# A change to a kernel

A Trainium2 kernel in raw Bass. Each change is traced through the code before it is run; then its result is given, and at the end why.

## The inputs

From the reference program:

~~~python
D_MODEL = 1024
BATCH = 1
SEQ = 256
DEPTH = 2
D_MIX = D_MODEL
D_CONV = D_MIX // 4
D_POOL = D_MIX // 4
D_ATTN = D_MIX // 2
N_HEADS = 4
HEAD_DIM = D_ATTN // (2 * N_HEADS)
V_DIM = 2 * HEAD_DIM
CONV_WIDTH = 31
POOL_WINDOWS = (2, 4, 8, 16)
N_POOL_GROUPS = len(POOL_WINDOWS)
POOL_GROUP_DIM = D_POOL // N_POOL_GROUPS
D_FF = 256 * ((8 * D_MODEL // 3 + 255) // 256)
D_IN = 2 * D_CONV + D_POOL + 3 * D_ATTN
Q_BLOCK = 128
NORM_EPS = 1e-6
CHUNK = 64
N_MIXERS = 2
N_A_LAYERS = (DEPTH + 1) // 2
N_B_LAYERS = DEPTH // 2
N_VRES = max(N_B_LAYERS - 1, 0)
PLE_DIM = 256
D_FF_2 = 2816
RMS_EPS = 1e-6
GMLP_BLOCK = 128
GMLP_WIDTH = 2 * D_MODEL
GMLP_GROUPS = 8
GMLP_GROUP_DIM = GMLP_WIDTH // GMLP_GROUPS
LN_EPS = 1e-5
RWKV_HEAD_DIM = 64
RWKV_HEADS = D_MODEL // RWKV_HEAD_DIM
DECAY_LORA = 64
AAA_LORA = 64
MV_LORA = 32
GATE_LORA = 160
GN_EPS = 64e-5
_drawn_inputs = setup_inputs
def setup_inputs(seed=0):
    out = dict(first_inputs(seed))
    for name, value in second_inputs(seed + 1).items():
        if name != "x":
            out[name + "_2"] = value
    return out
def setup_inputs(seed=0):
    import zlib
    import numpy as np
    out = dict(_drawn_inputs(seed))
    spreads = {}
    factors = {'conv_ln_gain': 4.245,
     'conv_ln_bias': 4.334,
     'q_norm': 3.16,
     'k_norm': 3.124,
     'attn_subln': 3.007,
     'ffn2_norm': 3.793,
     'a_b_in_2': 2.797,
     'b_k_k_2': 64.0,
     'b_a0_2': 2.678}
    for name, (base, spread) in spreads.items():
        noise = np.random.default_rng([zlib.crc32(name.encode()), seed]).standard_normal(out[name].shape)
        drawn = base * np.exp(spread * noise) if base else spread * noise
        out[name] = __import__('jax').numpy.asarray(drawn.astype(out[name].dtype))
    for name, factor in factors.items():
        out[name] = (out[name] * factor).astype(out[name].dtype)
    return out
~~~

## The kernel

This version passes the check below. Parts that the changes do not touch are left out, as marked.

~~~python
import math
from contextlib import ExitStack
import concourse.bass as bass
from concourse import mybir
F32 = mybir.dt.float32
F32R = mybir.dt.float32r
ALU = mybir.AluOpType
ACT = mybir.ActivationFunctionType
AX = mybir.AxisListType
P = 128
D = 1024
S = 256
NT = S // P
KT = D // P
# ... lines 15 to 18 left out
AHEAD = 4
BEFORE = 2
HALF = 512
# ... lines 22 to 24 left out
HD = 64
# ... lines 26 to 36 left out
        self.sem, self.base = sem, base
    def at(self, k):
        return self.base + k
class Order:
    def __init__(self, sem):
        self.sem = sem
        self.count = 0
# ... lines 44 to 49 left out
class Stage:
    def __init__(self, sync=nothing, scalar=nothing, vector=nothing, gpsimd=nothing, tensor=nothing):
        self.sync, self.scalar, self.vector, self.gpsimd, self.tensor = sync, scalar, vector, gpsimd, tensor
class Core:
    def __init__(self, nc, ctx, dram):
        self.nc = nc
        self.dram = dram
        def sb(name, shape, dt=F32):
            return ctx.enter_context(nc.sbuf_tensor(name, shape, dt))
        self.sem = lambda name: ctx.enter_context(nc.semaphore(name))
# ... lines 60 to 63 left out
        self.act_hi, self.act_lo = self.act[:, :, 0, :], self.act[:, :, 1, :]
# ... lines 65 to 71 left out
        self.work = sb("work", [P, 20, UNIT])
        self.rb = sb("rb", [P, S])
        self.small = sb("small", [P, 512])
        self.cols = sb("cols", [P, dram["cols"].shape[1]])
# ... lines 76 to 78 left out
        self.bank = [ctx.enter_context(nc.psum_tensor(f"bank{i}", [P, HALF], F32)) for i in range(8)]
# ... lines 80 to 95 left out
    def marks(self, prefix, counts):
        out = {}
        for name, k in counts.items():
            full = prefix + name
            if full not in self.counted:
                self.counted[full] = [self.sem(full), 0]
            sem, base = self.counted[full]
            out[name] = Mark(sem, base)
            self.counted[full][1] += k
        return out
# ... lines 106 to 108 left out
        first = self.first_unit
# ... lines 110 to 115 left out
    def load_unit(self, sp, n):
# ... lines 117 to 120 left out
        sp.dma_start(self.raw[:, n % RING, :], self.dram["w"][n, :, :]).then_inc(self.landed[n % RING], 16)
# ... lines 122 to 124 left out
    def split_hi(self, act, n):
        if n >= self.units:
            return
        act.wait_ge(self.landed[n % RING], 16 * (n // RING + 1))
        if n >= RING:
            act.wait_ge(self.unit_used, n - RING + 1)
        self.nc.scalar.activation(self.w_hi[:, n % RING, :], self.raw[:, n % RING, :],
                                  ACT.Copy).then_inc(self.hi_ready, 1)
    def split_lo(self, dve, n):
        if n >= self.units:
            return
        dve.wait_ge(self.hi_ready, n + 1)
        self.nc.vector.tensor_tensor(self.w_lo[:, n % RING, :], self.raw[:, n % RING, :],
                                     self.w_hi[:, n % RING, :].bitcast(F32),
                                     ALU.subtract).then_inc(self.lo_ready, 1)
# ... lines 140 to 145 left out
def unit_done(c, eng, n):
    eng.wait_ge(c.unit_used, n + 1)
def product_b(c, pe, n, out, there=None):
    unit_there(c, pe, n)
    for k in range(KT):
        if there:
            there(pe, k)
        w = slice(k * P, (k + 1) * P)
        last = three_products(c.nc, out[:, 0:S], c.w_hi[:, n % RING, w], c.w_lo[:, n % RING, w],
                              c.act_hi[:, k, :], c.act_lo[:, k, :], k == 0, k == KT - 1)
    last.then_inc(c.unit_used, 1)
def product_a(c, pe, n, k, count, outs, tile0=0, there=None, done=None):
    unit_there(c, pe, n)
    if there:
        there(pe, 2 * k + 1)
# ... lines 161 to 167 stand in the diff
                                  k == 0 and j == 0, k == count - 1 and j == 1)
        if done and k == count - 1 and t == 0:
            last.then_inc(done.sem, 1)
    last.then_inc(c.unit_used, 1)
def banks(c):
    return lambda t, h: c.bank[2 * t + h][:, :]
def start_stage(c):
    nc = c.nc
    s = c.marks("start_", {"const": 16, "cols": 16})
    def sync(sp):
        for t in range(NT):
            sp.dma_start(c.x[:, t, :], c.dram["x"][t * P:(t + 1) * P, :]).then_inc(c.x_in[t].sem, 16)
        sp.dma_start(c.const[:, :], c.dram["const"][:, :]).then_inc(s["const"].sem, 16)
        sp.dma_start(c.cols[:, :], c.dram["cols"][:, :]).then_inc(s["cols"].sem, 16)
# ... lines 182 to 186 left out
        act.wait_ge(s["cols"].sem, 16)
    def vector(dve):
        dve.wait_ge(s["cols"].sem, 16)
        dve.wait_ge(s["const"].sem, 16)
    def gpsimd(pool):
        pool.wait_ge(s["cols"].sem, 16)
        pool.wait_ge(s["const"].sem, 16)
    x_in = c.marks("start_", {"x0": 16, "x1": 16})
    c.x_in = [x_in["x0"], x_in["x1"]]
    return Stage(sync, scalar, vector, gpsimd, tensor)
class Join:
    QUADS = [(0, 0), (1, 0), (0, 1), (1, 1)]
    ROWS = [(0, 0), (0, 1), (1, 0), (1, 1)]
    PLACE = [5, 7, 5, 7, 0, 2, 0, 2]
    def __init__(self, c, gain_col, by=None, sources=None, row=None, post=None, start=False, spread=True,
# ... lines 202 to 204 left out
        self.early = row is None and not start
        self.added = self.squared = self.made_high = self.made_low = 0
        self.first_unit = None
        self.gain_col, self.by, self.sources, self.row, self.post = gain_col, by, sources, row, post
        self.start, self.spread = start, spread
        self.order = order or (self.ROWS if row is not None else self.QUADS)
        if row is not None or post is not None:
            self.gain, self.gain_number = c.next_gain()
        counts = {"turned": 4, "low": KT, "root": 2}
# ... lines 214 to 240 left out
        at = (k // 2 % 2) * S
# ... lines 242 to 249 left out
        sem, value = self.quarters[number - 1]
        eng.wait_ge(sem, value)
    def load(self, sp):
        if self.row is not None or self.post is not None:
            row = self.row if self.row is not None else self.post[0]
            sp.dma_start(self.gain, self.c.dram["rows"][row, :, :]).then_inc(self.c.row_in, 16)
# ... lines 256 to 271 left out
    def tile_there(self, pe, k):
        pe.wait_ge(self.s["low"].sem, self.s["low"].at(k + 1))
# ... lines 274 to 280 left out
    def rows_there(self, eng):
        eng.wait_ge(self.s["spread_out"].sem, self.s["spread_out"].at(1))
    def scale_there(self, eng):
        eng.wait_ge(self.s["root"].sem, self.s["root"].at(NT))
# ... lines 285 to 299 left out
    def high(self, act):
        c, s = self.c, self.s
        k = self.made_high
        self.made_high += 1
        if k % 4 == 0:
            act.wait_ge(s["turned"].sem, s["turned"].at(2 + k // 2))
        if k >= 2:
            act.wait_ge(s["low"].sem, s["low"].at(k - 1))
        self.nc.scalar.activation(c.act_hi[:, k, :], self.tile(k), ACT.Copy,
                                  scale=self.gain_of(k)).then_inc(s["high"].sem, 1)
# ... lines 310 to 319 left out
    def scalar(self, act):
# ... lines 321 to 344 left out
        if self.spread:
            act.wait_ge(s["spread"].sem, s["spread"].at(1))
            self.nc.scalar.activation(c.rb[:, :], c.bank[1][:, 0:S], ACT.Copy).then_inc(s["spread_out"].sem, 1)
# ... lines 348 to 369 left out
    def sum_parts(self, out, parts, t, eps, mean):
        self.nc.vector.scalar_tensor_tensor(out[:, t:t + 1], parts[:, 2 * t:2 * t + 1], eps,
                                            parts[:, 2 * t + 1:2 * t + 2], ALU.add, ALU.add).then_inc(mean.sem, 1)
    def add_y(self, dve):
# ... lines 374 to 384 left out
        self.nc.vector.scalar_tensor_tensor(self.x(t, h), y, by, self.x(t, h), ALU.mult,
                                            ALU.add).then_inc(s["x_new"].sem, 1)
    def low(self, dve):
        c, s = self.c, self.s
        k = self.made_low
        self.made_low += 1
        if self.plain is not None:
            if k == 0:
                self.rows_there(dve)
                dve.wait_ge(s["turned"].sem, s["turned"].at(4))
            self.nc.vector.scalar_tensor_tensor(self.plain[:, k, :], self.tile(k), self.gain_of(k), c.rb[:, :],
                                                ALU.mult, ALU.mult).then_inc(s["low"].sem, 1)
            return
        dve.wait_ge(s["high"].sem, s["high"].at(k + 1))
        self.nc.vector.scalar_tensor_tensor(c.act_lo[:, k, :], self.tile(k), self.gain_of(k),
                                            c.act_hi[:, k, :].bitcast(F32), ALU.mult,
                                            ALU.subtract).then_inc(s["low"].sem, 1)
# ... lines 402 to 449 left out
        self.c, self.nc, self.by, self.sources, self.row, self.out = c, c.nc, by, sources, row, out
# ... lines 451 to 456 left out
        sem, value = self.quarters[number - 1]
# ... lines 458 to 500 left out
    return Stage(scalar=join.scalar, vector=join.vector, gpsimd=join.gpsimd, tensor=join.tensor)
def run_stages(c, *stages):
    with c.nc.Block() as block:
        @block.sync
        def _(sp):
            for stage in stages:
                stage.sync(sp)
        @block.scalar
        def _(act):
            for stage in stages:
                stage.scalar(act)
        @block.vector
        def _(dve):
            for stage in stages:
                stage.vector(dve)
        @block.gpsimd
        def _(pool):
            for stage in stages:
                stage.gpsimd(pool)
        @block.tensor
        def _(pe):
            for stage in stages:
                stage.tensor(pe)
def ffn_stage(c, join, out):
    nc = c.nc
    count = 3 * FT
    first = join.take_units(count)
# ... lines 528 to 614 left out
                                ALU.add).then_inc(s["product"].sem, 1)
        dve.wait_ge(s["silu_scaled"].sem, value("silu_scaled", i, t + 1))
        dve.wait_ge(s["product"].sem, value("product", i, 3 * t + 1, 3))
        nc.vector.tensor_tensor(c.gated[:, p, :], c.silu_scaled[:, p, :], c.up_sum[:, p, :],
                                ALU.mult).then_inc(s["product"].sem, 1)
        dve.wait_ge(s["product"].sem, value("product", i, 3 * t + 2, 3))
        if t >= 2:
            dve.wait_ge(c.unit_used, used_value(i, 3 * (t - 2) + 4))
        nc.vector.tensor_copy(c.g_hi[:, p, :], c.gated[:, p, :]).then_inc(s["product"].sem, 1)
        dve.wait_ge(s["product"].sem, value("product", i, 3 * t + 3, 3))
# ... lines 625 to 664 left out
            pe.wait_ge(s["product"].sem, value("product", i, 3 * (t - 2) + 1, 3))
# ... lines 666 to 695 left out
def project_stage(c, tiles, tile0, out, there=None):
    per = tiles // 2
    count = 2 * per
    first = c.take_units(count)
    quad = out.s["quad"]
    out.quarters = [(quad.sem, quad.at(1)), (c.unit_used, first + per),
                    (quad.sem, quad.at(2)), (c.unit_used, first + count)]
    def sync(sp):
        c.load_units(sp, first, count)
        out.load(sp)
    def scalar(act):
        for m in range(count + BEFORE - AHEAD):
            c.split_hi(act, first + AHEAD + m)
            if m == per and out.early:
                out.first_half_scalar(act)
    def vector(dve):
        for m in range(count + BEFORE - AHEAD):
            c.split_lo(dve, first + AHEAD + m)
            if m == per and out.early:
                out.first_half_vector(dve)
    def tensor(pe):
        for h in range(2):
            for k in range(per):
                product_a(c, pe, first + h * per + k, k, per, [c.bank[h], c.bank[2 + h]], tile0,
                          there if h == 0 else None, quad)
                if h == 1 and k == 0 and out.early:
                    out.turn(pe)
                    out.turn(pe)
    return Stage(sync, scalar, vector, tensor=tensor)
def mixer_buffers(c):
    class Buffers:
        pass
    def halves(slot, at=0, width=S):
        return c.work[:, slot, at:at + 2 * width].rearrange("p (i s) -> p i s", i=2)
# ... lines 730 to 741 left out
    b.bias = b.aT
    b.centred, b.centred2 = halves(3), halves(5)
    b.std, b.var = c.work[:, 4, 0:S], c.work[:, 4, S:2 * S]
# ... lines 745 to 749 left out
def mixer_stage(c, join, layer, col, lambda_init, out):
    nc = c.nc
    b = mixer_buffers(c)
    count = 26
    first = join.take_units(count)
# ... lines 755 to 776 left out
    ms, rstd = sm[:, 0:32], sm[:, 32:64]
# ... lines 778 to 783 left out
    def at(name, k):
        return s[name].sem, s[name].at(k)
# ... lines 786 to 839 left out
    def product(pe, n, h, k):
# ... lines 841 to 940 left out
    def scalar(act):
# ... lines 942 to 945 left out
                nc.scalar.activation(b.bias[:, m, :], b.dist, ACT.Copy, scale=-slopes[m]).then_inc(s["bias"].sem, 1)
# ... lines 947 to 996 left out
        nc.scalar.activation(b.std, b.var, ACT.Sqrt).then_inc(s["ln_scalar"].sem, 1)
        c.split_hi(act, W + 8)
        act.wait_ge(*at("ln_vector", 3))
        for i in range(2):
            nc.scalar.activation(b.normed[:, i, :], b.centred[:, i, :], ACT.Silu, scale=c.cols[:, ln_col + i:ln_col + i + 1],
                                 bias=c.cols[:, ln_col + 2 + i:ln_col + 3 + i]).then_inc(s["ln_scalar"].sem, 1)
        act.wait_ge(*at("ln_scalar", 4))
        nc.scalar.activation(c.act_hi[:, CONV:CONV + 2, :], b.normed, ACT.Copy).then_inc(s["ln_scalar"].sem, 1)
        c.split_hi(act, W + 9)
    def scaled_rows(dve, dst, bank, done):
        nc.vector.tensor_tensor(dst, bank[:, 0:S], c.rb[:, :], ALU.mult).then_inc(s[done].sem, 1)
# ... lines 1008 to 1011 left out
    def make_z(dve, i):
        dve.wait_ge(*at("scaled", 2 * i + 2))
# ... lines 1014 to 1030 left out
    def sum_heads(dve, i):
# ... lines 1032 to 1034 left out
        nc.vector.tensor_scalar(part, part, 1.0 / HD, EPS, ALU.mult, ALU.add).then_inc(s["sq_sum"].sem, 1)
    def normalise(dve, i):
        dve.wait_ge(*at("rstd", i + 1))
# ... lines 1038 to 1048 left out
    def mix_probs(dve, h):
        dve.wait_ge(*at("probs", 2 * h + 2))
        two, l0, l1 = slice(2 * h, 2 * h + 2), total[:, 4 * h:4 * h + 2], total[:, 4 * h + 2:4 * h + 4]
# ... lines 1052 to 1059 left out
        last.then_inc(s["mixed"].sem, 1)
    def mean_out(dve, pair):
        dve.wait_ge(*at("o_square", 4 * pair + 4))
        four = slice(4 * pair, 4 * pair + 4)
        nc.vector.tensor_tensor(o_ms[:, four], o_ms[:, four], eps_l2[:, four], ALU.add).then_inc(s["o_mean"].sem, 1)
# ... lines 1065 to 1070 left out
    def out_low(dve, h):
        dve.wait_ge(*at("oT_hi", h + 1))
        nc.vector.scalar_tensor_tensor(c.act_lo[:, ATTN + h, :], pair_of(c.bank[head_bank[h]], 1), subg,
                                       c.act_hi[:, ATTN + h, :].bitcast(F32), ALU.mult,
                                       ALU.subtract).then_inc(s["oT_lo"].sem, 1)
    def pool_windows(dve):
        w = slice(POOL_PAD, POOL_PAD + S)
        rcnt = c.const[:, C_RCNT:C_RCNT + 2 * S].rearrange("p (i s) -> p i s", i=2)
        low, high = slice(0, 64), slice(64, 128)
# ... lines 1080 to 1093 left out
        nc.vector.tensor_tensor(b.diff, b.diff, b.upad[:, :, w], ALU.subtract).then_inc(s["diff"].sem, 1)
    def vector(dve):
# ... lines 1096 to 1100 left out
        nc.vector.tensor_reduce(lam2, lam_v.rearrange("p (i n) -> p i n", i=2), AX.X, ALU.add).then_inc(s["lam_sum"].sem, 1)
# ... lines 1102 to 1136 left out
        dve.wait_ge(*at("bias", AH))
# ... lines 1138 to 1157 left out
        c.split_lo(dve, W + 5)
# ... lines 1159 to 1166 left out
        c.split_lo(dve, W + 6)
# ... lines 1168 to 1174 left out
        c.split_lo(dve, W + 7)
# ... lines 1176 to 1179 left out
        nc.vector.tensor_tensor(b.centred, b.conv, pair_of(ln_bank, 0).unsqueeze(1).to_broadcast([P, 2, S]),
                                ALU.subtract).then_inc(s["ln_vector"].sem, 1)
        dve.wait_ge(*at("ln_tensor", 2))
        nc.vector.tensor_scalar(b.var, pair_of(ln_bank, 1), EPS, None, ALU.add).then_inc(s["ln_vector"].sem, 1)
        dve.wait_ge(*at("ln_scalar", 2))
        order.link(dve, nc.vector.reciprocal(b.std, b.std))
        nc.vector.tensor_tensor(b.centred, b.centred, b.std.unsqueeze(1).to_broadcast([P, 2, S]),
                                ALU.mult).then_inc(s["ln_vector"].sem, 1)
        c.split_lo(dve, W + 8)
        dve.wait_ge(*at("ln_scalar", 5))
        nc.vector.tensor_tensor(c.act_lo[:, CONV:CONV + 2, :], b.normed, c.act_hi[:, CONV:CONV + 2, :].bitcast(F32),
                                ALU.subtract).then_inc(s["ln_vector"].sem, 1)
        c.split_lo(dve, W + 9)
    def gpsimd(pool):
        nc.gpsimd.memset(c.work[:, 3, 0:2 * (S + 2 * PAD)], 0.0).then_inc(s["zeroed"].sem, 1)
        nc.gpsimd.memset(c.work[:, 5, 0:2 * (S + 2 * POOL_PAD)], 0.0).then_inc(s["zeroed"].sem, 1)
        for i in range(2):
            part = slice(16 * i, 16 * i + 16)
            pool.wait_ge(*at("sq_sum", i + 1))
            nc.gpsimd.tensor_tensor(rstd[:, part], ms[:, part], c.half[:, 0:16], ALU.pow).then_inc(s["rstd"].sem, 1)
        for pair in range(2):
            part = slice(4 * pair, 4 * pair + 4)
# ... lines 1202 to 1261 stand in the diff
        self.t = t
        self.r, self.a, self.k, self.b, self.v = (w[:, i + t, :] for i in (6, 4, 12, 16, 2))
        self.y = self.r
        free = [c.recur[:, i, :] for i in range(KT)]
        self.rT, self.aT, self.bT, self.kT = (
            free[i].rearrange("p (h s) -> p h s", h=PAIRS) for i in (4, 5, 6, 7))
        self.base, self.sa, self.state = free[0], free[1], free[2][:, 0:HALF]
        self.rb = w[:, 18, :].rearrange("p (g n) -> p g n", g=4)
        self.up_low, self.strict_incl = w[:, 19, 512:640], w[:, 19, 640:768]
        self.ident, self.levels = c.const[:, 640:704], c.const[:, 704:1024]
        self.solver = [Solver(w[:, i:i + 2, :]) for i in (0, 8, 10, 14)]
        self.gram_bank = [c.bank[i] for i in ((4, 5, 6, 7, 0, 1, 2, 3), (5, 6, 7, 4, 2, 3, 0, 1))[t]]
        self.turns = c.marks("mix_", {"turned": 8, "out_a": 4, "out_d": 4})
        self.solved = c.marks("mix_", {"made": 2})["made"]
# ... lines 1276 to 1287 left out
    def turn(self, c, pe, i):
        src, _, half = self.jobs[i]
# ... lines 1290 to 1295 left out
    def turn_out(self, c, eng, i):
        _, dst, half = self.jobs[i]
        turned = self.turns["turned"]
        eng.wait_ge(turned.sem, turned.at(i + 1))
        out, bank = dst[:, 4 * half:4 * half + 4, :], self.job_bank[i][:, :].rearrange("p (h s) -> p h s", h=4)
        if i % 2 == 0:
            c.nc.scalar.activation(out, bank, ACT.Copy).then_inc(self.turns["out_a"].sem, 1)
# ... lines 1303 to 1315 left out
        self.low, self.low_part, self.p1, self.kv = (part(1, i) for i in range(4))
def feature_view(units):
    return units.rearrange("p a (b s) -> p (a b) s", s=S)
def rwkv_load_stage(c):
    c.lora_in = c.single("lora_in")
    def sync(sp):
        def load(out, name):
            sp.dma_start(out, c.dram[name][:, :]).then_inc(c.lora_in.sem, 16)
# ... lines 1324 to 1329 left out
def rwkv_in_stage(c, join, mu_col, recurrence):
    nc = c.nc
    R = recurrence[0]
    hT, dx, mixed = (feature_view(c.work[:, i:i + 2, :]) for i in (4, 0, 2))
# ... lines 1334 to 1347 left out
    count = 24
    first = join.take_units(count)
# ... lines 1350 to 1361 left out
    def at(name, n):
        return s[name].sem, s[name].at(n)
# ... lines 1364 to 1369 left out
    def sync(sp):
        sp.wait_ge(join.s["gained"].sem, join.s["gained"].at(4))
        sp.dma_start(c.work[:, 18, :], c.dram["rrows"][0, :, :]).then_inc(s["rows"].sem, 16)
        sp.dma_start(c.gate_tail[96:128, :], c.dram["g2_tail"][:, :]).then_inc(c.g2_in.sem, 16)
        for m in range(count):
            c.load_unit(sp, first + RING + m)
            if m == 2:
                sp.wait_ge(*at("narrow", WA_LOW))
                sp.dma_start(c.work[:, 11, :], c.dram["rrows"][1, :, :]).then_inc(s["rows"].sem, 16)
            if m == 12:
                sp.wait_ge(*at("value", KK))
                sp.dma_start(c.work[:, 18, :], c.dram["rrows"][2, :, :]).then_inc(s["rows"].sem, 16)
                sp.wait_ge(*at("narrow_act", 3))
                sp.wait_ge(*at("wide", 2))
                sp.dma_start(c.work[:, 19, 512:768], c.dram["smask"][:, :]).then_inc(s["rows"].sem, 16)
        unit_done(c, sp, first + count - 1)
        sp.dma_start(c.recur[:, 3, :], c.dram["g2"][:, :]).then_inc(c.g2_in.sem, 16)
    def tensor(pe):
# ... lines 1388 to 1397 left out
        for m in range(count):
# ... lines 1399 to 1401 left out
            if m in (8, 10):
                pe.wait_ge(*at("low", KT + m // 2 - 3))
            if m == 16:
                pe.wait_ge(*at("decay", CHUNK_DECAY))
            if m in (16, 18):
                pe.wait_ge(*at("low", KT + 2 + m // 2 - 7))
# ... lines 1408 to 1418 left out
            if m == 3:
                pe.wait_ge(*at("wide_out", 2))
                pe.wait_ge(*at("mixed", MIX_G))
# ... lines 1422 to 1453 left out
    def k_there(pe, i):
        pe.wait_ge(*at("low", i + 1))
# ... lines 1456 to 1461 left out
    def high(act, name, tile0, h):
        act.wait_ge(*at("mixed", NEXT[name] + h + 2))
        tiles = slice(4 * h, 4 * h + 4)
        nc.scalar.activation(c.act_hi[:, tile0 + 4 * h:tile0 + 4 * h + 4, :], mixed[:, tiles, :],
                             ACT.Copy).then_inc(s["high"].sem, 1)
# ... lines 1467 to 1475 left out
    def scalar(act):
# ... lines 1477 to 1482 left out
        for i in range(KT):
            act.wait_ge(*at("mixed", i + 1))
            nc.scalar.activation(c.act_hi[:, i, :], mixed[:, i, :], ACT.Copy).then_inc(s["high"].sem, 1)
# ... lines 1486 to 1531 left out
    def mix(dst, n, lo, hi):
        for i in range(lo, hi):
            last = nc.vector.scalar_tensor_tensor(dst[:, i, :], dx[:, i, :], mu(n, i), hT[:, i, :], ALU.mult, ALU.add)
        return last
    def low(dve, name, tile0, h):
        dve.wait_ge(*at("high", NEXT[name] + h + 1))
        a, tiles = slice(tile0 + 4 * h, tile0 + 4 * h + 4), slice(4 * h, 4 * h + 4)
        nc.vector.tensor_tensor(c.act_lo[:, a, :], mixed[:, tiles, :], c.act_hi[:, a, :].bitcast(F32),
                                ALU.subtract).then_inc(s["low"].sem, 1)
# ... lines 1541 to 1551 left out
                mix(mixed, 1, i, i + 1).then_inc(s["mixed"].sem, 1)
# ... lines 1553 to 1555 left out
                                        ALU.subtract).then_inc(s["low"].sem, 1)
# ... lines 1557 to 1562 left out
                mix(xg, 5, 0, KT).then_inc(s["mixed"].sem, 1)
            if m in (2, 3):
                mix(mixed, 0, 4 * (m - 2), 4 * (m - 1)).then_inc(s["mixed"].sem, 1)
# ... lines 1566 to 1577 left out
                mix(mixed, 2, 0, 4).then_inc(s["mixed"].sem, 1)
            if m == 8:
                mix(mixed, 2, 4, 8).then_inc(s["mixed"].sem, 1)
# ... lines 1581 to 1621 left out
    return Stage(sync, scalar, vector, gpsimd, tensor), Mark(s["rows"].sem, s["rows"].at(ALL_ROWS))
def solve_stage(c, R, head):
# ... lines 1624 to 1634 left out
    bank = R.gram_bank
# ... lines 1636 to 1643 left out
    def col(q, part=0):
# ... lines 1645 to 1793 left out
    return Stage(scalar=scalar, vector=vector, gpsimd=gpsimd, tensor=tensor)
# ... lines 1795 to 1810 left out
        for first, left, done in ((0, R.aT, "sa_bank"), (2, R.rT, "y_bank")):
# ... lines 1812 to 1873 left out
        bank = c.bank[4]
        at = 96 + 2 * t + ch
# ... lines 1876 to 1920 left out
    return Stage(scalar=scalar, vector=vector, tensor=tensor)
class Head:
    def __init__(self, c, recurrence, rows):
        self.c, self.nc, self.rows = c, c.nc, rows
# ... lines 1925 to 1936 left out
        self.total, self.mean, self.var, self.rstd = ([c.small[:, i + 16 * t:i + 16 * (t + 1)] for t in range(NT)]
                                                      for i in (128, 160, 192, 224))
# ... lines 1939 to 1941 left out
    def at(self, name, n):
        return self.s[name].sem, self.s[name].at(n)
# ... lines 1944 to 1947 left out
    def sync(self, sp):
        c = self.c
        sp.wait_ge(c.step_state.sem, c.step_state.at(2))
        sp.dma_start(self.ln1, c.dram["rrows"][4, :, :]).then_inc(self.rows.sem, 16)
        sp.wait_ge(*self.at("vb", 2))
        sp.dma_start(self.ln0, c.dram["rrows"][3, :, :]).then_inc(self.rows.sem, 16)
# ... lines 1954 to 1956 left out
    def add_shift(self, dve, t):
        dve.wait_ge(self.rows.sem, self.rows.at(16))
        dve.wait_ge(*self.at("vb", 1 + 2 * t))
        self.nc.vector.tensor_tensor(self.vb[t], self.vb[t], self.ln1, ALU.add).then_inc(self.s["vb"].sem, 1)
    def sum(self, dve, t):
        dve.wait_ge(self.c.y_made.sem, self.c.y_made.at(4 + 6 * t))
        self.nc.vector.tensor_reduce(self.total[t], self.grouped(self.y[t]), AX.X, ALU.add).then_inc(self.s["stat"].sem, 1)
        dve.wait_ge(*self.at("stat", 5 * t + 1))
        self.nc.vector.tensor_scalar(self.mean[t], self.total[t], 1.0 / HD, None, ALU.mult).then_inc(self.s["stat"].sem, 1)
    def centre(self, dve, t):
        dve.wait_ge(*self.at("stat", 5 * t + 2))
        y = self.grouped(self.y[t])
        self.nc.vector.tensor_tensor(y, y, self.over(self.mean[t]), ALU.subtract).then_inc(self.s["stat"].sem, 1)
# ... lines 1970 to 1972 left out
    def variance(self, dve, t):
        dve.wait_ge(*self.at("squared", t + 1))
        self.nc.vector.tensor_reduce(self.var[t], self.grouped(self.junk[t]), AX.X, ALU.add).then_inc(
            self.s["stat"].sem, 1)
        dve.wait_ge(*self.at("stat", 5 * t + 4))
        self.nc.vector.tensor_scalar(self.var[t], self.var[t], 1.0 / HD, 64e-5, ALU.mult, ALU.add).then_inc(
            self.s["stat"].sem, 1)
    def root(self, pool, t):
        pool.wait_ge(*self.at("stat", 5 * t + 5))
        self.nc.gpsimd.tensor_tensor(self.rstd[t], self.var[t], self.c.const[:, C_HALF:C_HALF + HEADS],
                                     ALU.pow).then_inc(self.s["rstd"].sem, 1)
# ... lines 1984 to 1999 left out
        tok, cols = slice(t * P, (t + 1) * P), slice(h * HALF, (h + 1) * HALF)
# ... lines 2001 to 2007 left out
        cols = slice(h * HALF, (h + 1) * HALF)
# ... lines 2009 to 2016 left out
    def normal(self, dve, t, cols, n):
        dve.wait_ge(*self.at("rstd", t + 1))
        y = self.grouped(self.y[t][:, cols])
        heads = slice(cols.start // HD, cols.stop // HD)
        rstd = self.rstd[t][:, heads].unsqueeze(2).to_broadcast([P, heads.stop - heads.start, HD])
        self.nc.vector.tensor_tensor(y, y, rstd, ALU.mult).then_inc(self.s["z"].sem, 1)
# ... lines 2023 to 2027 left out
    def plus(self, dve, t, cols, n):
        dve.wait_ge(*self.at("z", 3 * n - 1))
        y = self.y[t][:, cols]
        self.nc.vector.tensor_tensor(y, y, self.shift[t][:, cols], ALU.add).then_inc(self.s["z"].sem, 1)
# ... lines 2032 to 2038 left out
    def high(self, act, t, k):
        tok = slice(t * P, (t + 1) * P)
        if k % 4 == 0:
            act.wait_ge(*self.at("turned", 2 if t == 0 else 3 + k // 4))
        if k >= 2:
            act.wait_ge(*self.at("low", KT * t + k - 1))
        self.nc.scalar.activation(self.c.act_hi[:, k, tok], self.tile(t, k), ACT.Copy).then_inc(self.s["high"].sem, 1)
    def low(self, dve, t, k):
        tok = slice(t * P, (t + 1) * P)
        dve.wait_ge(*self.at("high", KT * t + k + 1))
        self.nc.vector.tensor_tensor(self.c.act_lo[:, k, tok], self.tile(t, k), self.c.act_hi[:, k, tok].bitcast(F32),
                                     ALU.subtract).then_inc(self.s["low"].sem, 1)
# ... lines 2051 to 2061 left out
    def vector(self, dve):
        whole, halves = slice(0, D), (slice(0, HALF), slice(HALF, D))
# ... lines 2064 to 2080 left out
    def tile_there(self, pe, k):
        pe.wait_ge(*self.at("low", KT + k + 1))
    def stage(self):
        return Stage(self.sync, self.scalar, self.vector, self.gpsimd, self.tensor)
def ple_stages(c, join, i, out):
    nc = c.nc
    count = 10
    first = join.take_units(count)
# ... lines 2089 to 2092 left out
    def sync(sp):
        sp.dma_start(pt, c.dram["pt"][i, :, :, :]).then_inc(s["p_in"].sem, 16)
        c.load_units(sp, first, count)
        out.load(sp)
    def scalar_before(act):
        act.wait_ge(s["p_in"].sem, s["p_in"].at(16))
        nc.scalar.activation(c.act_hi[:, KT:KT + 2, :], pt, ACT.Copy).then_inc(s["p_hi"].sem, 1)
    def vector_before(dve):
        dve.wait_ge(s["p_hi"].sem, s["p_hi"].at(1))
        nc.vector.tensor_tensor(c.act_lo[:, KT:KT + 2, :], pt, c.act_hi[:, KT:KT + 2, :].bitcast(F32),
                                ALU.subtract).then_inc(s["p_lo"].sem, 1)
# ... lines 2104 to 2113 left out
    def tensor(pe):
        join.tile_there(pe, 3)
        for h in range(2):
            for k in range(4):
                product_a(c, pe, first + 2 + h * 4 + k, k, 4, [gate(0, h), gate(1, h)], 0,
                          join.tile_there if h == 0 else None)
    def scalar(act):
        for m in range(count + BEFORE - AHEAD):
            c.split_hi(act, first + AHEAD + m)
        join.scale_there(act)
        for h in range(2):
            unit_done(c, act, first + 5 + 4 * h)
            for t in range(NT):
                nc.scalar.activation(c.work[:, t, h * HALF:(h + 1) * HALF], gate(t, h)[:, :], ACT.Sigmoid,
                                     scale=join.scale[:, t:t + 1]).then_inc(s["gate"].sem, 1)
    def vector(dve):
        for m in range(count + BEFORE - AHEAD):
            c.split_lo(dve, first + AHEAD + m)
        for h in range(2):
            for t in range(NT):
                dve.wait_ge(s["gate"].sem, s["gate"].at(2 * h + t + 1))
                g = c.work[:, t, h * HALF:(h + 1) * HALF]
# ... lines 2136 to 2184 stand in the diff
                for t in range(NT):
                    last = nc.vector.scalar_tensor_tensor(
                        chunk(t, n), v_bank(t, n)[:, :], join.scale[:, t:t + 1],
                        bias[:, n * HALF:(n + 1) * HALF], ALU.mult, ALU.add)
# ... lines 2189 to 2234 stand in the diff
        stages = [start_stage(c)]
        join = Join(c, col["ffn1_norm0"], start=True)
        for l in range(DEPTH):
            lambda_init = 0.8 - 0.6 * math.exp(-0.3 * l)
            after = Join(c, col[f"mix_norm{l}"], 0.5, banks(c))
            stages += [join_stage(join), ffn_stage(c, join, after), join_stage(after)]
            join, after = after, Join(c, col[f"ffn2_norm{l}"], 1.0, banks(c), quads=2)
            stages += [mixer_stage(c, join, l, col, lambda_init, after), join_stage(after)]
            join = Join(c, col["ffn1_norm1"] if l == 0 else col["g0_0"], 0.5, banks(c),
                        post=(row[f"post_norm{l}"], col[f"post_norm{l}"]))
            stages += [ffn_stage(c, after, join)]
        for i in range(DEPTH):
            plain = feature_view(c.work[:, 4:6, :]) if i else None
            after = Join(c, col[f"g{i}_2"], 0.5, banks(c), row=row[f"g{i}_1"], plain=plain)
# ... lines 2249 to 2260 stand in the diff
                head = Head(c, recurrence, rows)
                stages += [inner]
                for t in range(NT):
# ... lines 2264 to 2271 stand in the diff
            def ple(t, h):
                return c.work[:, t, h * HALF:(h + 1) * HALF]
            if i < DEPTH - 1:
                after = Join(c, col[f"g{i + 1}_0"], 1.0, ple, row=row[f"g{i}_7"], order=Join.QUADS, quads=4)
            else:
                after = Finish(c, 1.0, ple, row[f"g{i}_7"], out, Join.QUADS)
            before, main = ple_stages(c, join, i, after)
            stages += [before, join_stage(join), main]
            join = after
        stages += [Stage(join.sync, join.scalar, join.vector, join.gpsimd)]
        run_stages(c, *stages)
class Layout:
    def __init__(self):
        self.cols, self.col_at, self.rows, self.row_at = [], {}, [], {}
# ... lines 2286 to 2342 left out
        at = C_RCNT + (g // 2) * S
# ... lines 2344 to 2346 left out
def rwkv_masks():
    import numpy as np
    i = np.arange(P)
    row, col = i[:, None], i[None, :]
# ... lines 2351 to 2353 left out
    first = [chunk & (row < col), chunk & (row <= col), own_row == own]
# ... lines 2355 to 2362 left out
    first = np.concatenate([tiles(a["b_w1_2"][0]), tiles(a["b_a1_2"][0])], axis=2).reshape(P, UNIT)
# ... lines 2364 to 2372 left out
    rows = [a["b_k_k_2"][0], a["b_k_a_2"][0], a["b_r_k_2"][0].reshape(-1), a["b_lnx_2"][0][0], a["b_lnx_2"][0][1]]
# ... lines 2374 to 2379 left out
def kernel(**inputs):
# ... lines 2381 to 2433 left out
    dram = {k: nc.dram_tensor(k + "_dram", v.shape, F32, kind="ExternalInput").ap()
# ... lines 2435 to 2439 left out
~~~

## The check

Each version is built for the chip and then run in the instruction-level simulator with its race detector on. The run must end, and the outputs must be finite and agree with the reference within bounds. A version can fail by a data race, a semaphore race, a deadlock, NaN or inf, wrong values, a read of memory that it has not written, or a refusal by the build. The simulator fills memory that was never written with NaN and refuses most reads of bytes that still belong to an earlier tile.

## Change 1, to the kernel above

~~~diff
--- before.py
+++ after.py
@@ -161,7 +161,7 @@
     for t in range(NT):
         tok = slice(t * P, (t + 1) * P)
         for j in range(2):
-            a = tile0 + 2 * k + j
+            a = (tile0 + 2 * k + j) % (2 * KT)
             w = slice(j * HALF, (j + 1) * HALF)
             last = three_products(c.nc, outs[t][:, :], c.act_hi[:, a, tok], c.act_lo[:, a, tok],
                                   c.w_hi[:, n % RING, w], c.w_lo[:, n % RING, w],
@@ -1202,60 +1202,6 @@
             pool.wait_ge(*at("o_mean", pair + 1))
             nc.gpsimd.tensor_tensor(o_rstd[:, part], o_ms[:, part], c.half[:, 0:4], ALU.pow).then_inc(s["o_rstd"].sem, 1)
     return Stage(sync, scalar, vector, gpsimd, tensor)
-def gmlp_mix_stage(c, bs_row, gain_col):
-    nc = c.nc
-    UT = 16
-    v = c.work[:, 0:4, :].rearrange("p (t a) n -> p t (a n)", t=NT)
-    u = c.work[:, 6:10, :].rearrange("p a (b s) -> p (a b) s", s=S)
-    ws = c.work[:, 10, :].rearrange("p (g i) -> p g i", g=8)
-    bs = c.work[:, 11, :].rearrange("p (g i) -> p g i", g=8)
-    mixed = c.work[:, 12:16, :].rearrange("p a (b s) -> p (a b) s", s=S)
-    s = c.marks("mix_", {"w1_in": 16, "rows": 16, "masked": 1, "product": UT, "scaled": UT, "y": UT, "y_hi": UT})
-    with nc.Block() as block:
-        @block.sync
-        def _(sp):
-            sp.dma_start(ws, c.dram["ws"][:, :, :]).then_inc(s["w1_in"].sem, 16)
-            sp.dma_start(c.work[:, 11, :], c.dram["rows"][bs_row, :, :]).then_inc(s["rows"].sem, 16)
-        @block.gpsimd
-        def _(pool):
-            pool.wait_ge(s["w1_in"].sem, s["w1_in"].at(16))
-            nc.gpsimd.memset(ws[64:128, :, 0:64], 0.0).then_inc(s["masked"].sem, 1)
-        @block.tensor
-        def _(pe):
-            pe.wait_ge(s["masked"].sem, s["masked"].at(1))
-            for q in range(UT):
-                if q >= 8:
-                    pe.wait_ge(s["scaled"].sem, s["scaled"].at(q - 7))
-                for t in range(NT):
-                    last = nc.tensor.matmul(c.bank[q % 8][:, t * P:(t + 1) * P],
-                                            v[:, t, q * P:(q + 1) * P], ws[:, q // 2, :],
-                                            start=True, stop=True)
-                last.then_inc(s["product"].sem, 1)
-        @block.vector
-        def _(dve):
-            dve.wait_ge(s["rows"].sem, s["rows"].at(16))
-            for q in range(UT + 2):
-                if q < UT:
-                    dve.wait_ge(s["product"].sem, s["product"].at(q + 1))
-                    nc.vector.scalar_tensor_tensor(
-                        mixed[:, q, :].rearrange("p (t i) -> p t i", t=NT),
-                        c.bank[q % 8][:, 0:S].rearrange("p (t i) -> p t i", t=NT),
-                        c.cols[:, gain_col + q:gain_col + q + 1],
-                        bs[:, q // 2:q // 2 + 1, :].to_broadcast([P, NT, P]),
-                        ALU.mult, ALU.add).then_inc(s["scaled"].sem, 1)
-                if 1 <= q <= UT:
-                    dve.wait_ge(s["scaled"].sem, s["scaled"].at(q))
-                    nc.vector.tensor_tensor(u[:, q - 1, :], u[:, q - 1, :], mixed[:, q - 1, :],
-                                            ALU.mult).then_inc(s["y"].sem, 1)
-                if q >= 2:
-                    dve.wait_ge(s["y_hi"].sem, s["y_hi"].at(q - 1))
-                    nc.vector.tensor_tensor(c.act_lo[:, q - 2, :], u[:, q - 2, :],
-                                            c.act_hi[:, q - 2, :].bitcast(F32), ALU.subtract)
-        @block.scalar
-        def _(act):
-            for q in range(UT):
-                act.wait_ge(s["y"].sem, s["y"].at(q + 1))
-                nc.scalar.activation(c.act_hi[:, q, :], u[:, q, :], ACT.Copy).then_inc(s["y_hi"].sem, 1)
 class Recurrence:
     def __init__(self, c, t):
         w = c.work
@@ -2136,49 +2082,103 @@
                 nc.vector.tensor_tensor(g, g, proj(t, h)[:, :], ALU.mult).then_inc(quad.sem, 1)
     return (Stage(sync, scalar_before, vector_before, tensor=tensor_before),
             Stage(scalar=scalar, vector=vector, tensor=tensor))
-def gmlp_in_stage(c, join, rows, bias_col):
+def gmlp_stage(c, join, rows, bs_row, bias_col, gain_col):
     nc = c.nc
     v = c.work[:, 0:4, :].rearrange("p (t a) n -> p t (a n)", t=NT)
     bias = c.work[:, 4:6, :].rearrange("p a n -> p (a n)")
     u = c.work[:, 6:10, :].rearrange("p a (b s) -> p (a b) s", s=S)
+    ws = c.work[:, 10, :].rearrange("p (g i) -> p g i", g=8)
+    bs = c.work[:, 11, :].rearrange("p (g i) -> p g i", g=8)
+    mixed = c.work[:, 12:16, :].rearrange("p a (b s) -> p (a b) s", s=S)
     stats = c.small[:, 0:48].rearrange("p (t q s) -> p t q s", t=NT, q=4)
     mv = c.small[:, 48:52].rearrange("p (t s) -> p t s", t=NT)
     ve = c.small[:, 52:54]
     rstd = c.small[:, 54:56]
     half = c.const[:, 128:130]
-    UT = 16
+    PAIR = 8
+    U_BANK = (0, 1, 2, 3, 0, 1, 6, 7)
     count = 32
     first = join.take_units(count)
-    s = c.marks("mix_", {"rows": 32, "v_biased": 4, "v_made": 4, "u_scaled": UT, "var": 1, "rstd": 1})
+    s = c.marks("mix_", {"rows": 32, "mix_rows": 32, "masked": 1, "v_biased": 4, "v_made": 4, "u_scaled": PAIR,
+                         "u_made": PAIR, "var": 1, "rstd": 1, "v_normal": 2, "product": PAIR, "scaled": PAIR, "y": PAIR,
+                         "high": PAIR, "low": PAIR})
+    def at(name, n):
+        return s[name].sem, s[name].at(n)
     def chunk(t, n):
         return v[:, t, n * HALF:(n + 1) * HALF]
     def v_bank(t, n):
         return c.bank[4 + n % 2 + 2 * t]
+    def mix_bank(j):
+        return c.bank[4 + j % 2]
+    def both(x, j):
+        return x[:, 2 * j:2 * j + 2, :]
+    def target(x, j):
+        a = (KT + 2 * j) % (2 * KT)
+        return x[:, a:a + 2, :]
+    def halves(bank):
+        return bank[:, :].rearrange("p (a s) -> p a s", a=2)
     def sync(sp):
         for a in range(2):
             sp.dma_start(c.work[:, 4 + a, :], c.dram["rows"][rows + a, :, :]).then_inc(s["rows"].sem, 16)
+        sp.dma_start(ws, c.dram["ws"][:, :, :]).then_inc(s["mix_rows"].sem, 16)
+        sp.dma_start(c.work[:, 11, :], c.dram["rows"][bs_row, :, :]).then_inc(s["mix_rows"].sem, 16)
         c.load_units(sp, first, count)
+    def u_made(act, p):
+        act.wait_ge(*at("u_scaled", p + 1))
+        for i in (2 * p, 2 * p + 1):
+            last = nc.scalar.activation(u[:, i, :], u[:, i, :], ACT.Gelu_apprx_tanh,
+                                        bias=c.cols[:, bias_col + i:bias_col + i + 1])
+        last.then_inc(s["u_made"].sem, 1)
+    def high(act, j):
+        act.wait_ge(*at("y", j + 1))
+        nc.scalar.activation(target(c.act_hi, j), both(u, j), ACT.Copy).then_inc(s["high"].sem, 1)
     def scalar(act):
-        for m in range(count + 1):
-            if m < count:
-                c.split_hi(act, first + AHEAD + m)
+        for m in range(count):
+            c.split_hi(act, first + AHEAD + m)
             if m in (4, 8, 12, 16):
                 n = m // 4 - 1
-                act.wait_ge(s["v_biased"].sem, s["v_biased"].at(n + 1))
+                act.wait_ge(*at("v_biased", n + 1))
                 for t in range(NT):
                     last = nc.scalar.activation(chunk(t, n), chunk(t, n), ACT.Gelu_apprx_tanh)
                 last.then_inc(s["v_made"].sem, 1)
-            if m > 16:
-                i = m - 17
-                act.wait_ge(s["u_scaled"].sem, s["u_scaled"].at(i + 1))
-                nc.scalar.activation(u[:, i, :], u[:, i, :], ACT.Gelu_apprx_tanh,
-                                     bias=c.cols[:, bias_col + i:bias_col + i + 1])
+            if m >= 18 and m % 2 == 0:
+                u_made(act, (m - 18) // 2)
+            if 26 <= m < 30:
+                high(act, m - 26)
+        u_made(act, PAIR - 1)
+        unit_done(c, act, first + count - 1)
+        for j in range(4, PAIR):
+            high(act, j)
+    def scale_u(dve, p):
+        if p == 0:
+            join.rows_there(dve)
+        unit_done(c, dve, first + 17 + 2 * p)
+        nc.vector.tensor_tensor(both(u, p), halves(c.bank[U_BANK[p]]), c.rb[:, :].unsqueeze(1).to_broadcast([P, 2, S]),
+                                ALU.mult).then_inc(s["u_scaled"].sem, 1)
+    def scale_mixed(dve, j):
+        if j == 0:
+            dve.wait_ge(*at("mix_rows", 32))
+        dve.wait_ge(*at("product", j + 1))
+        for q in (2 * j, 2 * j + 1):
+            at_q = (q % 2) * S
+            last = nc.vector.scalar_tensor_tensor(
+                mixed[:, q, :].rearrange("p (t i) -> p t i", t=NT),
+                mix_bank(j)[:, at_q:at_q + S].rearrange("p (t i) -> p t i", t=NT),
+                c.cols[:, gain_col + q:gain_col + q + 1], bs[:, j:j + 1, :].to_broadcast([P, NT, P]), ALU.mult, ALU.add)
+        last.then_inc(s["scaled"].sem, 1)
+    def multiply(dve, j):
+        dve.wait_ge(*at("u_made", j + 1))
+        dve.wait_ge(*at("scaled", j + 1))
+        nc.vector.tensor_tensor(both(u, j), both(u, j), both(mixed, j), ALU.mult).then_inc(s["y"].sem, 1)
+    def low(dve, j):
+        dve.wait_ge(*at("high", j + 1))
+        nc.vector.tensor_tensor(target(c.act_lo, j), both(u, j), target(c.act_hi, j).bitcast(F32),
+                                ALU.subtract).then_inc(s["low"].sem, 1)
     def vector(dve):
         join.scale_there(dve)
-        dve.wait_ge(s["rows"].sem, s["rows"].at(32))
-        for m in range(count + 1):
-            if m < count:
-                c.split_lo(dve, first + AHEAD + m)
+        dve.wait_ge(*at("rows", 32))
+        for m in range(count):
+            c.split_lo(dve, first + AHEAD + m)
             if m in (4, 8, 12, 16):
                 n = m // 4 - 1
                 unit_done(c, dve, first + m - 1)
@@ -2189,46 +2189,75 @@
                 last.then_inc(s["v_biased"].sem, 1)
             if m in (6, 10, 14, 18):
                 n = (m - 6) // 4
-                dve.wait_ge(s["v_made"].sem, s["v_made"].at(n + 1))
+                dve.wait_ge(*at("v_made", n + 1))
                 for t in range(NT):
                     last = nc.vector.bn_stats(stats[:, t, n, :], chunk(t, n))
-            if m > 16:
-                i = m - 17
-                if i == 0:
-                    join.rows_there(dve)
-                unit_done(c, dve, first + m - 1)
-                nc.vector.tensor_tensor(u[:, i, :], c.bank[i % 4][:, 0:S], c.rb[:, :],
-                                        ALU.mult).then_inc(s["u_scaled"].sem, 1)
             if m == 18:
                 c.dve_order.link(dve, last)
                 for t in range(NT):
                     last = nc.vector.bn_aggr(mv[:, t, :], stats[:, t, :, :])
                 c.dve_order.link(dve, last)
                 nc.vector.tensor_scalar(ve, mv[:, :, 1], 1e-5, None, ALU.add).then_inc(s["var"].sem, 1)
-            if m == 20:
-                dve.wait_ge(s["rstd"].sem, s["rstd"].at(1))
-                for t in range(NT):
-                    nc.vector.tensor_scalar(v[:, t, :], v[:, t, :], mv[:, t, 0:1], rstd[:, t:t + 1],
-                                            ALU.subtract, ALU.mult)
+            if m in (19, 20):
+                dve.wait_ge(*at("rstd", 1))
+                t = m - 19
+                nc.vector.tensor_scalar(v[:, t, :], v[:, t, :], mv[:, t, 0:1], rstd[:, t:t + 1],
+                                        ALU.subtract, ALU.mult).then_inc(s["v_normal"].sem, 1)
+            if m >= 18 and m % 2 == 0:
+                scale_u(dve, (m - 18) // 2)
+            if m >= 24:
+                scale_mixed(dve, m - 24)
+            if 25 <= m < 31:
+                multiply(dve, m - 25)
+            if 27 <= m < 31:
+                low(dve, m - 27)
+        scale_u(dve, PAIR - 1)
+        for j in range(6, PAIR):
+            multiply(dve, j)
+        for j in range(4, PAIR):
+            low(dve, j)
     def gpsimd(pool):
-        pool.wait_ge(s["var"].sem, s["var"].at(1))
+        join.scale_there(pool)
+        pool.wait_ge(*at("mix_rows", 32))
+        nc.gpsimd.memset(ws[64:128, :, 0:64], 0.0).then_inc(s["masked"].sem, 1)
+        pool.wait_ge(*at("masked", 1))
+        pool.wait_ge(*at("var", 1))
         nc.gpsimd.tensor_tensor(rstd, ve, half, ALU.pow).then_inc(s["rstd"].sem, 1)
+    def mix(pe, j):
+        if j == 0:
+            pe.wait_ge(*at("masked", 1))
+            pe.wait_ge(*at("v_normal", 2))
+        if j >= 2:
+            pe.wait_ge(*at("scaled", j - 1))
+        for q in (2 * j, 2 * j + 1):
+            for t in range(NT):
+                at_q = (q % 2) * S + t * P
+                last = nc.tensor.matmul(mix_bank(j)[:, at_q:at_q + P], v[:, t, q * P:(q + 1) * P], ws[:, j, :],
+                                        start=True, stop=True)
+        last.then_inc(s["product"].sem, 1)
     def tensor(pe):
         for n in range(4):
             if n >= 2:
-                pe.wait_ge(s["v_biased"].sem, s["v_biased"].at(n - 1))
+                pe.wait_ge(*at("v_biased", n - 1))
             for k in range(4):
                 product_a(c, pe, first + 4 * n + k, k, 4, [v_bank(0, n), v_bank(1, n)], 0,
                           join.tile_there if n == 0 else None)
             if n == 0:
                 join.spread_rows(pe)
-        for i in range(UT):
-            if i == 1:
+        for i in range(16):
+            p = i // 2
+            if i == 2:
                 join.rows_there(pe)
-            if i >= 4:
-                pe.wait_ge(s["u_scaled"].sem, s["u_scaled"].at(i - 3))
-            product_b(c, pe, first + 16 + i, c.bank[i % 4])
-    return Stage(sync, scalar, vector, gpsimd, tensor)
+            if i in (8, 10):
+                pe.wait_ge(*at("u_scaled", p - 3))
+            if i in (12, 14):
+                pe.wait_ge(*at("v_biased", 4))
+            product_b(c, pe, first + 16 + i, c.bank[U_BANK[p]][:, (i % 2) * S:(i % 2 + 1) * S])
+            if 7 <= i < 15:
+                mix(pe, i - 7)
+    def tile_there(pe, k):
+        pe.wait_ge(*at("low", k // 2 + 1))
+    return Stage(sync, scalar, vector, gpsimd, tensor), tile_there
 def program(nc, dram, out, col, row):
     with ExitStack() as ctx:
         c = Core(nc, ctx, dram)
@@ -2249,12 +2278,10 @@
             if i:
                 stages += [rwkv_load_stage(c)]
             stages += [join_stage(join), ffn_stage(c, join, after), join_stage(after)]
-            head = None
             if i == 0:
-                stages += [gmlp_in_stage(c, after, row["gmlp_bias_v0"], col["gmlp_bias_u"])]
-                run_stages(c, *stages)
-                gmlp_mix_stage(c, row["gmlp_bias_s"], col["gmlp_gain"])
-                stages = []
+                inner, there = gmlp_stage(c, after, row["gmlp_bias_v0"], row["gmlp_bias_s"], col["gmlp_bias_u"],
+                                          col["gmlp_gain"])
+                stages += [inner]
             else:
                 recurrence = [Recurrence(c, t) for t in range(NT)]
                 inner, rows = rwkv_in_stage(c, after, col["mu"], recurrence)
@@ -2264,8 +2291,9 @@
                     stages += [solve_stage(c, recurrence[t], head)]
                     stages += [step_stage(c, recurrence[t], None if t else recurrence[1], head)]
                 stages += [head.stage()]
+                there = head.tile_there
             after = Join(c, col[f"g{i}_4"], 1.0, banks(c), row=row[f"g{i}_3"], order=Join.QUADS, quads=2)
-            stages += [project_stage(c, KT if i else 2 * KT, 0, after, head.tile_there if head else None),
+            stages += [project_stage(c, KT if i else 2 * KT, 0 if i else KT, after, there),
                        join_stage(after)]
             join = Join(c, col[f"g{i}_6"], 0.5, banks(c), row=row[f"g{i}_5"], spread=False)
             stages += [ffn_stage(c, after, join)]
~~~

### Trace

1. The hunks in order.
 - `product_a`: the activation tile index becomes `(tile0 + 2 * k + j) % (2 * KT)`, modulo 16.
 - `gmlp_mix_stage` is removed, with its own Block, its DMA of `ws` and `bs`, and its memset, matmuls and act writes.
 - `gmlp_in_stage` becomes `gmlp_stage`. It adds `ws` (slot 10), `bs` (slot 11), `mixed` (slots 12-15), `U_BANK`, mix banks 4 and 5, and the marks `mix_rows`, `masked`, `u_made`, `v_normal`, `product`, `scaled`, `y`, `high`, `low`.
 - The scalar, vector, gpsimd and tensor streams of that stage are rewritten and `tile_there` is returned.
 - `program` drops the early `run_stages`, and `project_stage` gets tile0=8 and `there` for i=0.

2. Index rotation. `target(x, j)` starts at (8+2j)%16, so j=0..3 write act tiles 8..15 and j=4..7 write 0..7. In project, tiles=16 gives per=8; k=0 reads 8 and 9, k=3 reads 14 and 15, k=4 reads 0 and 1. Feature 2k+j therefore lies in tile (8+2k+j)%16, equal to the writer's place. Other `product_a` callers with printed tile0=0 have k up to 3. For the RWKV callers with tile0=8, 8+7 stays below 16, so the modulo changes nothing. `there(pe, 2k+1)` waits `low` at k+1, the pair k. The index holds.

3. Is the act overwrite safe? u and v products read act tiles 0..7 up to the last `product_b`, unit first+31. `high` for j=0..3 runs at m=26..29 and writes 8..15, which this stage's products do not read. The last earlier reader of tiles 8..15 is in an earlier stage; its units precede this stage's, and the reads of `bank` by the join follow `unit_used`. For j>=4 scalar runs `unit_done(c, act, first + count - 1)`, so `unit_used` reaches first+32 before tiles 0..7 change. `low` waits `high` at j+1, so it inherits that order. This closes.

4. PSUM, v part. `v_bank(0,n)` is 4,5,4,5 and `v_bank(1,n)` is 6,7,6,7. n=2 waits `v_biased` 1 and n=3 waits 2. `v_biased` n=3 is raised at vector m=16. u pairs: p=0..3 use banks 0..3, p=4 and 5 use 0 and 1, p=6 and 7 use 6 and 7. At n=0 the rows are spread into bank 1 and scalar copies them to `rb`; `i == 2`, the first product into bank 1, waits `rows_there`. Bank 0, written at i=0, and the other low banks were drained by the join's reading of y before `low`, or by the transposes, as the old code already had for banks 0..3. `tile_there` for n=0 waits on the `low` values; all turning into banks precedes them.

5. Two products share a bank now: i even writes columns 0..255, i odd 256..511, each with k==0 start. Does the second start clear the first group's bits? The PSUM page of the Trainium skill says a first matmul clears bits over the whole bank, but not data. The first group is finished before the second begins, since the queue starts and completes matmuls in order. Data stays, and the reader waits both: `unit_done(first + 17 + 2p)` means unit_used >= first+18+2p, covering i=2p+1. The read is `halves`, [P,2,256], against `rb` broadcast [P,2,S]. One PSUM input, one SBUF input. Legal.

6. Bank reuse by u. i=8 (p=4, bank 0) waits `u_scaled` at 1: pair 0 drained. i=10 (p=5, bank 1) waits 2. i=12, 14 (banks 6, 7) wait `v_biased` 4, so both t=1 banks are read. Each odd i follows with the same bank. No write meets an unread value.

7. Mix banks 4 and 5 hold v_bank(0,n). mix(0) waits `v_normal` 2, at vector m=20, after `v_biased` 4 at m=16. mix(j>=2) waits `scaled` at j-1: mix 2 waits 1, which drained bank 4. mix writes four 128-column groups, each start and stop; no accumulation, so bit clears do no harm. Mix j consumes v columns 2j*128 and on, while `ws[:, j, :]` matches old `ws[:, q // 2, :]`. fp32 operands, as before.

8. Does a cycle form? PE order: u products 0..7, mix 0 after i=7, i=8, mix 1, ..., i=14, mix 7, i=15. mix 0 needs `v_normal` 2 at vector m=20. Vector before that runs `scale_u(0)` at m=18 (after unit first+17, i=1), then `scale_u(1)` at m=20 after the v_normal op, needing i=3. Vector at m=20 first runs `split_lo(first+24)`, which needs `split_hi`; RING is unprinted, and the split of unit n waits `unit_used` n-RING+1. The scheme m → unit m+4 with `unit_done(first+m-1)` is the old pace: at m=20 the old code also waited first+19. So mix 0 is reachable: PE has i=0..7 (units to first+23), needing splits m<=19. Good.
 Vector m=22: `scale_u(2)` needs i=5. m=24: `scale_u(3)` needs i=7, then `scale_mixed(0)` needs mix 0, which follows i=7. PE i=8 needs unit first+24, split m=20. i=8 waits `u_scaled` 1. mix 1 follows i=8; m=25 `scale_mixed(1)` needs it. i=9 needs m=21. mix 2 waits `scaled` 1, m=24. mix 3 after i=10, which waits `u_scaled` 2. m=26: `scale_u(4)` needs i=9, `scale_mixed(2)` needs mix 2 after i=9. m=28: scale_u(5) needs i=11, mix 4 follows i=11. m=30: i=13, mix 6. m=31: mix 7 after i=14. i=14 needs unit first+30, split m=26. Nothing points forward.

9. Scalar against vector. Scalar m=18: `u_made(0)`; m=26: `u_made(4)` needs `u_scaled` 5 at vector m=26; then `high(0)` needs `y` 1 at vector m=25. m=27: `high(1)` needs `y` 2, vector m=26. Vector m=25 `multiply(0)` needs `u_made` 1 and `scaled` 1. Vector m=27 `split_lo` needs scalar `split_hi` m=27, which follows scalar's `high(0)`; y 1 is already set. `low(0)` needs `high` 1. Vector m=28 multiply(3) needs u_made 4, scalar m=24. m=30: multiply(5), u_made 6 is scalar m=28, whose `u_scaled` 6 is vector m=28; `low(3)` needs high 4, scalar m=29, needing y 4 at vector m=28. Scalar m=30: u_made(6), u_scaled 7, vector m=30, issued before multiply there. Tail: `scale_u(7)`, u_made(7), multiply(6), (7) need `scaled` 7 and 8, then high(4..7) need y 5..8 and low(4..7). No cycle.

10. Splits run to first+35 inside a 32-unit stage; project starts at `first + AHEAD`, continuing. `split_hi` at m=31 for unit first+35 needs unit first+35-RING used; PE's order reaches it, as in the v half.

11. DMA destinations. `ws` and `bs` land in slots 10 and 11 from the sync queue, with no wait printed before them. Formerly they were issued in a new Block, after everything. Now they follow the two bias DMAs into slots 4 and 5, which equally have no printed wait here. Who last used slots 10 and 11? The preceding stage is `ffn_stage` and its join; the ffn buffers' slots are not printed. `join` sync contains waits not printed, and loading the ffn units gates the sync queue: loading unit n reuses a ring slot. Does an ffn access of slots 10/11 remain open then? ffn's `gated`, `g_hi`, `silu_scaled` are Core fields; their definitions are left out. The printed lines do not show them in `work` 10 or 11. This stays the weakest spot. `join.scale_there(pool)` orders the memset after the join.

12. v and the small reads. v_normal reads `rstd` waited; `mv` was written before `ve`, with the link. PE waits `v_normal` 2 before reading both t. stats' last link covers `bn_stats` n=3 at m=18. `u_scaled` 8 and later counts match; `mix_rows` 32 is two DMAs, both needed at full total. `mixed` slot 12-15: written at j, read by multiply after `scaled`. For two writes the increment sits on the second; VectorE is FIFO, and the Vector page says a same-engine read needs a semaphore; the semaphore on the later op covers the earlier, the same for u_made on ScalarE.

13. `v_normal` for t=0 happens at m=19, while scalar's v Gelu writes ended by `v_made` 4 waited at m=18. The memset on `ws[64:128]` starts at partition 64 as before. After it, PE waits `masked`. `mix_` marks share names across stages; `product`, `scaled`, `high`, `low` use running bases, and increments of one name from different engines are conceivable: `scaled` in the mixer, `high` and `low` by the same engines. Waits are separated by stages chained through data. `masked` and `v_normal` are only here.

14. Project banks: out banks 0 and 2 first. Bank 0 was drained by `scale_u(4)`, bank 2 by `scale_u(2)`, before `low` 1 at m=27, which `there` waits. h=1 uses 1 and 3, drained by scale_u(5) at m=28 and scale_u(3); PE passes k=7 only after `low` 8. The join's work on banks 4..7 comes later still.

15. Forecast: the riskiest new access is the early DMA of `ws` and `bs` into slots 10 and 11, whose earlier users are in left-out lines; the next is the act overwrite, closed by `unit_done(c, act, first + count - 1)`. No printed line yields a fault, so a pass is expected, with a race as the alternative.

Verdict before the run: it passes the check (chance of passing: 75 in 100).

### Result

The version passed the check. It also gave the right result on a Trainium2 chip.

## Why change 1 passed

A near version failed with a data race:

~~~text
RaceCondition: Serialization hazard (Pool instruction with Q7 core 4 writing SBUF partitions 64-79 then Pool instruction with Q7 core 0 writing SBUF partitions 64-79): the earlier instruction is Pool instruction #270 and engine Pool is only synchronized with Pool instructions through #268 when the current instruction issues; two Q7 cores both reading, or both writing, the same 16 SBUF partitions at the same time can corrupt data and hang the Pool engine (seen on trn2 hardware). Make the Pool engine wait for the earlier instruction's completion before it issues the current one.
Earlier instruction:
[cut]
~~~

From that version to this one:

~~~diff
--- before.py
+++ after.py
@@ -2218,4 +2218,5 @@
             low(dve, j)
     def gpsimd(pool):
+        join.scale_there(pool)
         pool.wait_ge(*at("mix_rows", 32))
         nc.gpsimd.memset(ws[64:128, :, 0:64], 0.0).then_inc(s["masked"].sem, 1)
~~~

The easiest place to break is Pool's memset of `ws[64:128, :, 0:64]`, which now runs in the same Pool stream as the join's work. A Pool compute instruction counts its Q7 cores from its operand's start partition, so in the memset core 0 writes partitions 64-79. In an instruction that starts at partition 0, core 4 writes those partitions.

The near version lacked `join.scale_there(pool)`, the only line that differs. Before the memset it had only the `mix_rows` wait, which counts two DMAs and says nothing of the join's Pool instructions. Its message names Pool instruction #270, with core 4 writing partitions 64-79, followed by an instruction with core 0 on the same partitions, while Pool is synchronized only through #268. The pair is likely the join's last `root` instruction and this memset; the join's Pool lines are left out.

The added line waits `root` at `NT`, which is 2, the whole of its count. The rule comes from the message: the earlier Pool instruction must have completed before the next one issues. The GPSIMD page of the Trainium skill agrees that consecutive Pool instructions are no barrier between the cores. On the far side, `pool.wait_ge(*at("masked", 1))` keeps the later `rstd` instruction behind the memset; a version without that wait is not shown.

The trace in hindsight. No single step decided it: steps 2 to 10 and 12 to 14 closed the indices, banks and waits, step 11 left the slot 10 and 11 loads open, and the core hazard was never raised. Step 11 says `join.scale_there(pool)` "orders the memset after the join", which is true of the join's Pool instructions, yet gives no reason why Pool must wait for itself. Step 13 leaves the memset at "starts at partition 64 as before" without asking which cores write there. Step 15 then ranks the `ws` and `bs` loads as riskiest, while the near version failed on Pool.

One statement in step 11 is false: "`join` sync contains waits not printed". The join's printed return, `Stage(scalar=join.scalar, ...)`, passes no sync stream. Steps 4, 10 and 11 rested partly on left-out lines; the passing run reported no fault in the slot 10 and 11 loads.

To carry over. When a Pool instruction that starts at partition 64 is moved into a stream beside Pool instructions that start at 0, check for a wait on the earlier one's completion before it and on its own completion after it.
